# A change to a kernel

A Trainium2 kernel in raw Bass. Each change is traced through the code before it is run; then its result is given, and at the end why.

## The inputs

From the reference program:

~~~python
D_MODEL = 1024
BATCH = 1
SEQ = 256
DEPTH = 2
CHUNK = 64
PLE_DIM = 256
N_A = DEPTH // 2
N_B = DEPTH - N_A
POOL_WINDOWS = (2, 4, 8, 16)
N_POOL_GROUPS = len(POOL_WINDOWS)
POOL_GROUP_DIM = D_MODEL // N_POOL_GROUPS
POOL_WMAX = max(POOL_WINDOWS)
SB_HEADS = 16
SB_HEAD_DIM = D_MODEL // SB_HEADS
SB_SCALE = SB_HEAD_DIM ** -0.5
Q_BLOCK = 128
EPS = 1e-6
MLA_HEADS = 8
MLA_NOPE = 64
MLA_ROPE = 32
MLA_V = 64
MLA_QK = MLA_NOPE + MLA_ROPE
MLA_Q_RANK = 256
MLA_KV_RANK = 128
ROPE_THETA = 10000.0
MOBA_HEADS = 8
MOBA_HEAD_DIM = 64
MOBA_W = MOBA_HEADS * MOBA_HEAD_DIM
MOBA_BLOCK = 256
MOBA_TOPK = 3
MOBA_Q_CHUNK = 16
S5_GROUP = 16
S5_GROUPS = D_MODEL // S5_GROUP
S5_STATE = 64
S5_CHUNK = 128
DT_MIN = 1e-3
DT_MAX = 1e-1
D_FF = 4 * D_MODEL
N_EVEN = (DEPTH + 1) // 2
N_ODD = DEPTH // 2
IN_SIZES = [MLA_Q_RANK, MLA_KV_RANK, MLA_ROPE, MOBA_W, MOBA_W, MOBA_W]
IN_COLS = sum(IN_SIZES)
IN_SPLITS = [int(v) for v in np.cumsum(IN_SIZES)[:-1]]
def setup_inputs(seed=0):
    out = dict(first_inputs(seed))
    for name, value in second_inputs(seed + 1).items():
        if name != "x":
            out[name + "_2"] = value
    return out
def setup_inputs(seed=0):
    import zlib
    import numpy as np
    out = dict(_drawn_inputs(seed))
    spreads = {}
    factors = {'a_norm': 2.715,
     'a_scale': 3.822,
     'kv_norm': 5.144,
     'k_norm': 8.0,
     'b_norm': 5.034,
     'b_q_norm': 8.0,
     'mix_norm_g_2': 6.69,
     'g_cq_2': 8.0,
     'g_ckv_2': 8.0,
     'g_qn_mla_2': 8.0,
     'g_kn_mla_2': 8.0,
     'g_qn_moba_2': 8.0,
     'g_kn_moba_2': 8.0,
     'lam_re_2': 64.0,
     'lam_im_2': 34.816,
     'log_dt_2': 39.88,
     'b_re_2': 46.808,
     'b_im_2': 50.288,
     'c_re_2': 48.664,
     'c_im_2': 51.8,
     'ffn_norm_g_2': 8.0}
    for name, (base, spread) in spreads.items():
        noise = np.random.default_rng([zlib.crc32(name.encode()), seed]).standard_normal(out[name].shape)
        drawn = base * np.exp(spread * noise) if base else spread * noise
        out[name] = __import__('jax').numpy.asarray(drawn.astype(out[name].dtype))
    for name, factor in factors.items():
        out[name] = (out[name] * factor).astype(out[name].dtype)
    return out
~~~

## The kernel

This version passes the check below. Parts that the changes do not touch are left out, as marked.

~~~python
from contextlib import ExitStack
import concourse.bass as bass
from concourse import mybir
F32 = mybir.dt.float32
BF16 = mybir.dt.bfloat16
ALU = mybir.AluOpType
ACT = mybir.ActivationFunctionType
AX_X = mybir.AxisListType.X
P = 128
S, D = 256, 1024
NT = S // P
KC = D // P
EPS = 1e-6
WINDOWS = (2, 4, 8, 16)
RING = 5
# ... lines 16 to 18 left out
MH, MQK, MNOPE, MROPE = 8, 96, 64, 32
G, GI, GP = 64, 16, 64
L = 8
NC = S // L
FB = 8
# ... lines 24 to 38 left out
def constants():
# ... lines 40 to 62 left out
        pool[:, g, 256:384] = m[P:, P:]
# ... lines 64 to 70 stand in the diff
            bank = self.banks[self.turn % len(self.banks)]
            self.turn += 1
        q = len(self.bank)
        assert name not in self.at, name
# ... lines 75 to 85 stand in the diff
            u.add((stage, nb, t), freed_by)
# ... lines 87 to 133 left out
    for kind in ("moba", "mla"):
# ... lines 135 to 167 left out
    u.banks, u.turn = [4, 5, 6, 7], 0
# ... lines 169 to 186 left out
    u.banks, u.turn = list(range(8)), 4
# ... lines 188 to 218 left out
    for name, reader in (("inject", ("inject", 3)), ("taps", ("fir", 3)), ("readout", ("state_out", 3))):
# ... lines 220 to 226 left out
def mlp_loads(w, add, cols, layer):
    w1, w2 = w["w_ff1_2"][layer], w["w_ff2_2"][layer]
    for i in range(FB + 2):
        if i < FB:
            add(("f1", layer, i), [(0, cols(w1, 512 * i, 512 * i + 512))], (("f1", layer, i), 0, 1))
        if layer == 0 and i == 1:
            add("rawB", [(1024 * n, w[b][0].rearrange("g p i -> g (p i)")) for n, b in
                         enumerate(("b_re_2", "b_im_2", "b_re_2"))], ("bcT", 3))
            add("rawC", [(GP * n, w[c][0]) for n, c in enumerate(("c_re_2", "c_im_2", "c_re_2"))], ("bcT", 7))
# ... lines 236 to 248 stand in the diff
    blocks = loads(w)
    slot = {name: n % RING for n, (name, _, _) in enumerate(blocks)}
    landed = {}
    for n, (name, parts, _) in enumerate(blocks):
        before = landed[blocks[n - RING][0]] if n >= RING else 0
        landed[name] = before + 16 * len(parts)
    done = u.done
    with ExitStack() as ctx:
# ... lines 257 to 260 left out
        ps = [ctx.enter_context(nc.psum_tensor(f"bank{i}", [P, 512], F32)) for i in range(8)]
# ... lines 262 to 265 left out
        work = sb("work", [P, 12288])
# ... lines 267 to 291 left out
        gain_gi = sb("gain_gi", [P, G])
        log_dt = sb("log_dt", [G, 2])
        block_landed = [sem(f"block_landed{i}") for i in range(RING)]
# ... lines 295 to 311 left out
        chunked = [sem("chunked_a"), sem("chunked_b")]
# ... lines 313 to 316 left out
        def weights(name, k, n, at=0):
            return ring[:, slot[name], at:at + k * n].rearrange("p (k n) -> p k n", k=k)
        def tok(at, n=D):
# ... lines 320 to 323 left out
        q_tok, k_tok, v_tok, z_tok = (tok(2048 * n) for n in range(4))
# ... lines 325 to 340 left out
        probsT = aux[:, 4352:5504].rearrange("p (b n) -> p b n", b=3)
# ... lines 342 to 344 left out
        taps = aux[:, 5120:6144]
# ... lines 346 to 364 left out
# ... lines 365 to 381 stand in the diff
                    if name == "rawC":
                        dst = ring[0:rows, slot[name], 0:3072].rearrange("p (o r c) -> p r o c", o=GI, r=3)[:, at // GP]
# ... lines 384 to 406 stand in the diff
                    if ready:
                        ready(k)
                    for cc in range(2):
                        c = 2 * k + cc
                        if c < chunks:
                            for t in range(NT):
                                last = pe.transpose(b[0:width, cc * S + t * P:cc * S + t * P + P],
                                                    src[:, t, c * width:(c + 1) * width], ident)
                    last.then_inc(pe_done, 1)
            def product(stage, nb, name, stationary, k_chunks, width=512, turned_by=None, at=0):
                weights_here(name)
                wv = weights(name, k_chunks, width if at is None else width, 0) if at == 0 else at
# ... lines 419 to 425 stand in the diff
                    last.then_inc(pe_done, 1)
# ... lines 427 to 438 stand in the diff
                    for t in range(NT):
# ... lines 440 to 451 stand in the diff
# ... lines 452 to 488 left out
            turn("b", x, ready=x_gated(0))
# ... lines 490 to 501 stand in the diff
# ... lines 502 to 510 left out
                    pe.matmul(b[:, S:S + P], bf[:, 0, :], bf[:, 1, :], start=False, stop=False,
                              skip_group_check=True).then_inc(pe_done, 1)
# ... lines 513 to 519 stand in the diff
                    pe.matmul(b[:, S:S + P], tneg, sps[:, n % 3, S:S + P], start=False, stop=True,
                              skip_group_check=True).then_inc(pe_done, 1)
# ... lines 522 to 553 left out
            for kind in ("moba", "mla"):
# ... lines 555 to 557 left out
# ... lines 558 to 564 stand in the diff
# ... lines 565 to 598 left out
            def mlp(layer, ready):
                turn(("ffn", layer), x, ready=ready)
                acc = [ps[k] for k in range(4)]
                for i in range(FB + 2):
# ... lines 603 to 619 left out
                    if i >= 2:
# ... lines 621 to 623 left out
                        for t in range(NT):
                            for nb in range(2):
# ... lines 626 to 632 left out
                                if n == FB - 1:
                                    last.then_inc(pe_done, 1)
# ... lines 635 to 641 stand in the diff
                        last = pe.transpose(b[:, (q % 8) * G:(q % 8) * G + G],
                                            pw[:, q, :, :].rearrange("p r c -> p (r c)"), ident[0:G, 0:G])
                    last.then_inc(pe_done, 1)
                for k in range(8):
# ... lines 646 to 650 left out
                    for i in range(8):
# ... lines 652 to 654 left out
                        last = pe.transpose(b[:, i * G:(i + 1) * G], v[:, n, GP * swapped:GP * swapped + P],
# ... lines 656 to 670 stand in the diff
                                     readout[:, g, 0:L, :].rearrange("p k o -> p (k o)"),
# ... lines 672 to 683 stand in the diff
                    last = pe.transpose(b[:, g * NC:(g + 1) * NC], xg[:, f].rearrange("p j i -> p (j i)"),
                                        ident[0:NC, 0:NC])
                last.then_inc(pe_done, 1)
# ... lines 687 to 701 left out
            for n in range(4):
# ... lines 703 to 706 left out
                for fl in range(2):
# ... lines 708 to 710 left out
                    for k in range(L):
# ... lines 712 to 718 stand in the diff
# ... lines 719 to 725 left out
                last.then_inc(pe_done, 1)
            for n in range(4):
                b = begin(("state_outT", n))
                emptied(("state_out", 2 * (n // 2) + 1))
# ... lines 730 to 750 stand in the diff
                act.activation(dst, b[:, :] if src is None else src, func, scale=scale).then_inc(act_emptied, 1)
            def turned_out(stage, pairs, units=(1, 3), width=P):
                for k in units:
# ... lines 754 to 763 left out
# ... lines 764 to 773 stand in the diff
                             1.0 if m is None else rstd[:, m, t:t + 1], func)
            act.dma_start(x[:, :, :], w["x"].rearrange("b (t p) n -> p (b t) n", p=P)).then_inc(x_landed, 16)
            act.dma_start(cst[:, :], w["tables"]).then_inc(tables_landed, 16)
            act.dma_start(vrows[:, :], w["vecs"]).then_inc(vecs_landed, 16)
# ... lines 778 to 786 stand in the diff
# ... lines 787 to 798 left out
            def gate(name):
                b = filled(name)
# ... lines 801 to 813 stand in the diff
                tokens_out("k", nb, k_tok, 1)
# ... lines 815 to 822 left out
            for i in range(NH + 3):
# ... lines 824 to 830 stand in the diff
                if 2 <= i < NH + 2:
                    n = i - 2
                    b = filled(("loga", n))
                    act.activation(sticks[:, n % 3, :], b[:, 0:384], ACT.Exp).then_inc(act_emptied, 1)
# ... lines 835 to 838 left out
            for nb in range(2):
# ... lines 840 to 851 stand in the diff
# ... lines 852 to 862 left out
            for n, kind in enumerate(("moba", "mla")):
                moba = kind == "moba"
                tq, tk = turned_qk[kind]
                for which, dst, name in (("q", tq, "qn_" + kind), ("k", tk, "kn_" + kind)):
                    turned_out(which + kind, [(dst, name, True)], units=(1,) if moba else (1, 3),
# ... lines 868 to 876 stand in the diff
                                   accum_out=den[:, n, i, 1:2]).then_inc(act_emptied, 1)
            turned_out("o2", [(hT, None, False)])
            def mlp(layer, m):
# ... lines 880 to 896 stand in the diff
                    if layer == 0 and i == 1:
                        for k in range(3):
                            q = min(8, 20 - 8 * k)
                            copy_out(("powT", k), powT[:, 8 * k:8 * k + q, :].rearrange("p q g -> p (q g)"),
                                     bank(("powT", k))[:, 0:q * G])
# ... lines 902 to 921 stand in the diff
                b = filled(("inject", n))
                act.activation(states[:, 0, 1:NC + 1, 16 * n:16 * n + 16], b[:, :].rearrange("p (g c) -> p c g", g=16),
                               ACT.Copy).then_inc(act_emptied, 1)
            for n in range(4):
                copy_out(("injectx", n), states[:, 1, 1 + 8 * n:9 + 8 * n, :].rearrange("p c g -> p (c g)"))
            for n in range(4):
                b = filled(("state_out", n))
# ... lines 929 to 935 stand in the diff
                for t in range(NT):
                    gate((("gate", hh), 0, t))
# ... lines 938 to 954 stand in the diff
                    for n, (dst, name, one) in enumerate(pairs):
# ... lines 956 to 959 left out
                        for cc in range(min(2, chunks - 2 * k)):
                            c = 2 * k + cc
                            ins = dve.tensor_scalar(dst[0:width, c, :], b[0:width, cc * S:cc * S + S],
# ... lines 963 to 985 stand in the diff
                for t in range(NT):
                    b = filled(("mixed", nb, t))
                    emptied(("za", nb, t))
                    dve.tensor_tensor(h[:, t, nb * 512:(nb + 1) * 512], b[:, :], z_tok[:, t, nb * 512:(nb + 1) * 512],
                                      ALU.mult).then_inc(dve_emptied, 1)
# ... lines 991 to 995 left out
            def gate_in(name, t, nb, other, free):
# ... lines 997 to 1000 left out
# ... lines 1001 to 1007 stand in the diff
                dve.tensor_tensor(xs, xs, s, ALU.add).then_inc(x_updated, 1)
# ... lines 1009 to 1014 left out
            def norm_heads(buf, n, width):
                sq = squares[:, 0:n * width].rearrange("p (n c) -> p n c", n=n)
                k = headnorms[0] = headnorms[0] + 1
# ... lines 1018 to 1024 stand in the diff
            emptied(("k", 1, 1))
# ... lines 1026 to 1030 left out
            emptied(("zb", 1, 1))
# ... lines 1032 to 1038 stand in the diff
                    k = (i - 3) // 4
                    b = filled(("stick_out", k))
                    hv, zv = (a[:, :, 256 * k:256 * k + 256].rearrange("p t (n d) -> p n t d", d=HD) for a in (h, z_tok))
                    dve.tensor_tensor(hv, b[:, :].rearrange("p (n t d) -> p n t d", n=4, t=NT), zv, ALU.mult)\
                        .then_inc(dve_emptied, 1)
# ... lines 1044 to 1087 left out
            for n, kind in enumerate(("moba", "mla")):
# ... lines 1089 to 1093 left out
                for i in range(MH + 3):
# ... lines 1095 to 1102 left out
                    if i >= 3 and (i - 3) % 4 == 3:
# ... lines 1104 to 1107 left out
                        at = (512 if moba else 0) + 256 * k
# ... lines 1109 to 1116 left out
            def s5_powers():
                tau = 2 * np.pi
                c1 = 6.28125
                c2 = float(np.float32(np.round((tau - c1) * 2 ** 20) / 2 ** 20))
# ... lines 1121 to 1128 stand in the diff
                link(dve.tensor_scalar(lam[:, 10, :], lam[:, 4, :], 0.5 * np.pi, None, ALU.add))
                for a, o in ((lam[:, 4, :], lam[:, 6, :]), (lam[:, 10, :], lam[:, 7, :])):
# ... lines 1131 to 1135 left out
                    link(dve.scalar_tensor_tensor(out=o, in0=turns, scalar=-c3, in1=o, op0=ALU.mult, op1=ALU.add))
# ... lines 1137 to 1144 stand in the diff
                dve.tensor_tensor(es, e, sn, ALU.mult)
# ... lines 1146 to 1182 left out
            def s5_inputs():
                sgn = const("sgn")[:, 0:1]
                for k in range(8):
                    b = filled(("bcT", k))
                    dst = (Bs, Bx, Cs, Cx)[k // 2][:, 8 * (k % 2):8 * (k % 2) + 8, :].rearrange("p i g -> p (i g)")
                    if k < 4:
                        dve.tensor_copy(dst, b[:, :]).then_inc(dve_emptied, 1)
# ... lines 1190 to 1196 stand in the diff
                dve.tensor_tensor(m2, Bx, fi, ALU.mult)
                link(dve.tensor_tensor(m3, Bs, fi, ALU.mult))
# ... lines 1199 to 1211 stand in the diff
                bs, bx = (v[:, :, gs].rearrange("p i g -> p g i").unsqueeze(2).broadcast_to([P, 8, L, GI])
                          for v in (Bs, Bx))
                m1, m2 = (v[:, 0:1024].rearrange("p (g j i) -> p g j i", g=8, j=L) for v in (t1, t2))
# ... lines 1215 to 1227 stand in the diff
                                  .broadcast_to([P, L, 8, GI]), ALU.mult).then_inc(dve_emptied, 1)
            def mlp(layer, m):
                turned_out(("ffn", layer), [(hT, f"ffn{layer}", False)])
                means(m)
                for i in range(FB + 2):
# ... lines 1233 to 1239 stand in the diff
# ... lines 1240 to 1247 left out
                for t in range(NT):
                    for nb in range(2):
                        b = filled(("acc", layer, 2 * t + nb))
                        xs = x[:, t, nb * 512:(nb + 1) * 512]
# ... lines 1252 to 1272 stand in the diff
                                  gain_gi[:, 16 * n:16 * n + 16].unsqueeze(2).broadcast_to([P, 16, NC]),
                                  ALU.mult).then_inc(dve_emptied, 1)
# ... lines 1275 to 1277 left out
            for c in range(2, NC):
                before, now = states[:, :, c - 1, :], states[:, :, c, :]
# ... lines 1280 to 1286 left out
            for n in range(4):
# ... lines 1288 to 1292 left out
                ins.then_inc(dve_emptied, 1)
            for n in range(4):
                b = filled(("state_outT", n))
                yv = ybuf[:, 4 * (n // 2):4 * (n // 2) + 4, :].rearrange("p c s -> p (c s)")\
                    .rearrange("p (n j) -> p n j", j=L)[:, :, 4 * (n % 2):4 * (n % 2) + 4]
                dve.tensor_tensor(yv, yv, b[:, :].rearrange("p (j n) -> p n j", j=4), ALU.add).then_inc(dve_emptied, 1)
            for hh in range(2):
                for t in range(NT):
                    gate_in((("gate", hh), 0, t), t, hh, bank((("val", hh), 0, t))[:, :], (("val", hh), 0, t))
# ... lines 1302 to 1340 stand in the diff
                          for v in (Cs, Cx))
# ... lines 1342 to 1355 stand in the diff
# ... lines 1356 to 1390 left out
~~~

## The check

Each version is built for the chip and then run in the instruction-level simulator with its race detector on. The run must end, and the outputs must be finite and agree with the reference within bounds. A version can fail by a data race, a semaphore race, a deadlock, NaN or inf, wrong values, a read of memory that it has not written, or a refusal by the build. The simulator fills memory that was never written with NaN and refuses most reads of bytes that still belong to an earlier tile.

## Change 1, to the kernel above

~~~diff
--- before.py
+++ after.py
@@ -64,7 +64,7 @@
     return c, pool.reshape(P, NPOOL)
 class Units:
     def __init__(self):
-        self.at, self.bank, self.before, self.act, self.dve = {}, [], [], [], []
+        self.at, self.bank, self.before, self.by, self.count = {}, [], [], [], []
         self.last, self.turn, self.banks = {}, 0, list(range(8))
     def add(self, name, freed_by, bank=None):
         if bank is None:
@@ -75,11 +75,13 @@
         self.at[name] = q
         self.bank.append(bank)
         self.before.append(self.last.get(bank))
-        self.act.append((self.act[-1] if q else 0) + ("a" in freed_by))
-        self.dve.append((self.dve[-1] if q else 0) + ("v" in freed_by))
+        self.by.append(freed_by)
+        self.count.append(self.by.count(freed_by))
         self.last[bank] = q
     def done(self, name):
         return self.at[name] + 1
+    def emptied(self, name):
+        return self.count[self.at[name]]
 def gemm(u, stage, blocks, freed_by):
     for nb in range(blocks):
         for t in range(NT):
@@ -236,13 +238,6 @@
         if i >= 2:
             add(("f2", layer, i - 2), [(0, w2[512 * (i - 2):512 * (i - 2) + 512, :].rearrange("(k p) n -> p k n", p=P))],
                 ("f2", (FB - 1) * layer + i - 2) if i - 2 < FB - 1 else ("acc", layer, 3))
-class Reader:
-    def __init__(self, eng):
-        self.eng, self.seen = eng, {}
-    def need(self, semaphore, value):
-        if value > self.seen.get(semaphore.name, 0):
-            self.eng.wait_ge(semaphore, value)
-            self.seen[semaphore.name] = value
 def program(nc, w, out):
     import numpy as np
     u = plan()
@@ -365,17 +360,16 @@
         block = ctx.enter_context(nc.Block())
         @block.sync
         def _(sp):
-            r = Reader(sp)
             stores = {"inject": w_stored, "readout": v_stored, "taps": t_stored}
             for n, (name, parts, _) in enumerate(blocks):
                 if n >= RING:
                     reader = blocks[n - RING][2]
                     if reader[0] == "f2":
-                        r.need(f2_done, reader[1] + 1)
+                        sp.wait_ge(f2_done, reader[1] + 1)
                     else:
-                        r.need(pe_done, done(reader))
+                        sp.wait_ge(pe_done, done(reader))
                 if name[0] in stores:
-                    r.need(stores[name[0]], 16 * 8)
+                    sp.wait_ge(stores[name[0]], 16 * 8)
                 for at, src in parts:
                     rows, cols = src.shape[0], src.shape[1] * (src.shape[2] if len(src.shape) > 2 else 1)
                     dst = ring[0:rows, slot[name], at:at + cols]
@@ -384,23 +378,25 @@
                     elif len(src.shape) > 2:
                         dst = dst.rearrange("p (k n) -> p k n", k=src.shape[1])
                     sp.dma_start(dst, src).then_inc(block_landed[slot[name]], 16)
-            r.need(dve_emptied, u.dve[u.at[("acc", 1, 3)]])
+            sp.wait_ge(dve_emptied, u.emptied(("acc", 1, 3)))
             sp.dma_start(out.rearrange("b (t p) n -> p (b t) n", p=P), x[:, :, :]).then_inc(out_stored, 16)
             sp.wait_ge(out_stored, 16)
         @block.tensor
         def _(pe):
-            r = Reader(pe)
             def begin(name):
                 before = u.before[u.at[name]]
-                if before is not None:
-                    r.need(act_emptied, u.act[before])
-                    r.need(dve_emptied, u.dve[before])
+                if before is not None and u.by[before] == "a":
+                    pe.wait_ge(act_emptied, u.count[before])
+                elif before is not None:
+                    pe.wait_ge(dve_emptied, u.count[before])
                 return bank(name)
             def emptied(name):
-                r.need(act_emptied, u.act[u.at[name]])
-                r.need(dve_emptied, u.dve[u.at[name]])
+                if u.by[u.at[name]] == "a":
+                    pe.wait_ge(act_emptied, u.emptied(name))
+                else:
+                    pe.wait_ge(dve_emptied, u.emptied(name))
             def weights_here(name):
-                r.need(block_landed[slot[name]], landed[name])
+                pe.wait_ge(block_landed[slot[name]], landed[name])
             def turn(stage, src, units=range(4), width=P, chunks=8, ready=None):
                 for k in units:
                     b = begin(("T", stage, k))
@@ -419,7 +415,7 @@
                 for t in range(NT):
                     b = begin((stage, nb, t))
                     for k in range(k_chunks):
-                        if turned_by:
+                        if turned_by and t == 0 and k % 2 == 0:
                             emptied(("T", turned_by, k // 2))
                         last = pe.matmul(b[:, 0:width], stationary[:, k, t * P:(t + 1) * P], wv[:, k, :],
                                          start=(k == 0), stop=(k == k_chunks - 1))
@@ -427,12 +423,12 @@
             def x_has(stage):
                 return lambda k: emptied((stage, k // 2, 1))
             def x_gated(before):
-                return lambda k: r.need(x_updated, before + (2 if k < 2 else 4))
-            r.need(tables_landed, 16)
-            r.need(vecs_landed, 16)
+                return lambda k: pe.wait_ge(x_updated, before + (2 if k < 2 else 4))
+            pe.wait_ge(tables_landed, 16)
+            pe.wait_ge(vecs_landed, 16)
             b = begin("vec")
             pe.transpose(b[:, 0:NVEC], vrows[:, :], ident[0:NVEC, 0:NVEC]).then_inc(pe_done, 1)
-            r.need(p_landed, 32)
+            pe.wait_ge(p_landed, 32)
             for l in range(2):
                 b = begin(("pT", l))
                 for cc in range(2):
@@ -440,12 +436,12 @@
                         last = pe.transpose(b[:, cc * S + t * P:cc * S + t * P + P],
                                             p_tok[:, l, t, cc * P:(cc + 1) * P], ident)
                 last.then_inc(pe_done, 1)
-            r.need(x_landed, 16)
+            pe.wait_ge(x_landed, 16)
             turn("a", x)
             for stage in ("u", "za"):
                 for nb in range(2):
                     product(stage, nb, (stage, nb), hT, KC, turned_by="a")
-            r.need(pools_landed, 16)
+            pe.wait_ge(pools_landed, 16)
             for g in range(4):
                 b = begin(("pool", g))
                 emptied(("u", g // 2, 1))
@@ -490,12 +486,12 @@
             for stage in ("k", "v"):
                 for nb in range(2):
                     product(stage, nb, (stage, nb), hT, KC, turned_by="b")
-            turn("k", k_tok, ready=lambda k: r.need(heads_normed, 1))
+            turn("k", k_tok, ready=lambda k: pe.wait_ge(heads_normed, 1))
             for stage in ("q", "zb"):
                 for nb in range(2):
                     product(stage, nb, (stage, nb), hT2, KC, turned_by="b")
-            turn("q", q_tok, ready=lambda k: r.need(heads_normed, 2))
-            r.need(masks_ready, 4)
+            turn("q", q_tok, ready=lambda k: pe.wait_ge(heads_normed, 2))
+            pe.wait_ge(masks_ready, 4)
             for i in range(NH + 3):
                 if i < NH:
                     b = begin(("logits", i))
@@ -513,7 +509,7 @@
                 if 2 <= i < NH + 2:
                     n = i - 2
                     b = bank(("loga", n))
-                    r.need(sp_ready, n + 1)
+                    pe.wait_ge(sp_ready, n + 1)
                     pe.matmul(b[:, 0:S], tneg, sps[:, n % 3, 0:S], start=False, stop=False, skip_group_check=True)
                     pe.matmul(b[:, P:S], allneg[:, :], sps[:, n % 3, S:S + P], start=False, stop=False,
                               skip_group_check=True)
@@ -558,7 +554,7 @@
                 for which, src, normed in (("q", qb if moba else qm, 3 if moba else 4),
                                            ("k", kb if moba else km, 6 if moba else 5)):
                     turn(which + kind, src, units=range(2 if moba else 4), width=P if moba else MQK,
-                         ready=lambda k: r.need(heads_normed, normed))
+                         ready=lambda k: pe.wait_ge(heads_normed, normed))
                 for i in range(MH + 3):
                     if i < MH:
                         b = begin(("scores", kind, i))
@@ -635,7 +631,7 @@
                         if n < FB - 1:
                             last.then_inc(f2_done, 1)
             def s5_coefficients():
-                r.need(powers_ready, 1)
+                pe.wait_ge(powers_ready, 1)
                 for k in range(3):
                     b = begin(("powT", k))
                     for q in range(8 * k, min(8 * k + 8, 20)):
@@ -656,15 +652,15 @@
                                             ident[0:G, 0:G])
                     last.then_inc(pe_done, 1)
             def s5_chunk(f):
-                r.need(injects_made, f + 1)
+                pe.wait_ge(injects_made, f + 1)
                 for k in range(2):
                     b = begin(("wT", f, k))
                     for g in range(4):
                         last = pe.transpose(b[:, g * P:(g + 1) * P],
                                             inject[:, 4 * k + g, :, :].rearrange("p j i -> p (j i)"), ident)
                     last.then_inc(pe_done, 1)
-                r.need(pads_filled, f + 1)
-                r.need(readouts_made, f + 1)
+                pe.wait_ge(pads_filled, f + 1)
+                pe.wait_ge(readouts_made, f + 1)
                 b = begin(("taps", f))
                 for g in range(8):
                     last = pe.matmul(b[:, 0:P], pads[:, g * P:(g + 1) * P],
@@ -672,12 +668,12 @@
                                      start=(g == 0), stop=(g == 7))
                 last.then_inc(pe_done, 1)
             mlp(0, x_has("w_o"))
-            turn("mix1", h, ready=lambda k: r.need(h_normed, 2))
+            turn("mix1", h, ready=lambda k: pe.wait_ge(h_normed, 2))
             b = begin("gain_gi")
-            r.need(gain_rows_ready, 1)
+            pe.wait_ge(gain_rows_ready, 1)
             pe.transpose(b[:, 0:G], gain_rows[:, 1, :], ident[0:G, 0:G]).then_inc(pe_done, 1)
             for n in range(4):
-                r.need(regrouped_a if n < 2 else regrouped_b, 1)
+                pe.wait_ge(regrouped_a if n < 2 else regrouped_b, 1)
                 b = begin(("ug", n))
                 for g in range(16):
                     f = 16 * n + g
@@ -712,7 +708,7 @@
                         last = pe.matmul(dst[:, :, k:L], wt[:, (f % 4) * 8 + k, :], src[:, :, 0:L - k],
                                          start=(k == 0), stop=(k == L - 1), skip_group_check=True)
                 last.then_inc(pe_done, 1)
-            r.need(states_ready, 1)
+            pe.wait_ge(states_ready, 1)
             for n in range(4):
                 b = begin(("state_out", n))
                 half, part = n // 2, n % 2
@@ -730,21 +726,20 @@
                 for jj in range(4):
                     last = pe.transpose(b[:, jj * P:(jj + 1) * P], yc[:, n // 2, 4 * (n % 2) + jj, :], ident)
                 last.then_inc(pe_done, 1)
-            r.need(gelu_ready, 4)
+            pe.wait_ge(gelu_ready, 4)
             for hh in range(2):
                 for name in ("val", "gate"):
                     product((name, hh), 0, (name, hh), hT2, KC)
             mlp(1, x_gated(8))
         @block.scalar
         def _(act):
-            r = Reader(act)
             steps_done = [0]
             def link(ins):
                 steps_done[0] += 1
                 ins.then_inc(act_step, 1)
                 act.wait_ge(act_step, steps_done[0])
             def filled(name):
-                r.need(pe_done, done(name))
+                act.wait_ge(pe_done, done(name))
                 return bank(name)
             def copy_out(name, dst, src=None, scale=1.0, func=ACT.Copy):
                 b = filled(name)
@@ -764,10 +759,10 @@
                     ins.then_inc(act_emptied, 1)
             def squares_of_x(m):
                 for t in range(NT):
-                    r.need(ssq_ready, 2 * m + t)
+                    act.wait_ge(ssq_ready, 2 * m + t)
                     act.activation(junk[:, :], x[:, t, :], ACT.Square, accum_out=ssq[:, m, t:t + 1]).then_inc(ssq_ready, 1)
             def root(m):
-                r.need(rstd_ready, m + 1)
+                act.wait_ge(rstd_ready, m + 1)
             def tokens_out(stage, nb, dst, m=None, func=ACT.Copy, width=512):
                 for t in range(NT):
                     copy_out((stage, nb, t), dst[:, t, nb * width:(nb + 1) * width], bank((stage, nb, t))[:, 0:width],
@@ -778,9 +773,9 @@
             for l in range(2):
                 act.dma_start(p_tok[:, l], w["p"][l, 0].rearrange("(t p) n -> p t n", p=P)).then_inc(p_landed, 16)
             act.dma_start(aux[:, 2048:2048 + NPOOL], w["pools"]).then_inc(pools_landed, 16)
-            r.need(x_landed, 16)
+            act.wait_ge(x_landed, 16)
             squares_of_x(0)
-            r.need(gains_ready, 3)
+            act.wait_ge(gains_ready, 3)
             for l in range(2):
                 copy_out(("pT", l), pT[:, l, :, :].rearrange("p c s -> p (c s)"))
             turned_out("a", [(hT, "a_norm", False)])
@@ -801,13 +796,13 @@
                 n = sigs[0]
                 sigs[0] += 1
                 if n >= 2:
-                    r.need(x_updated, n - 1)
+                    act.wait_ge(x_updated, n - 1)
                 act.activation(sig[:, n % 2, :], b[:, :], ACT.Sigmoid).then_inc(act_emptied, 1)
             for nb in range(2):
                 for t in range(NT):
                     gate(("gate0", nb, t))
             turned_out("b", [(hT, "kv_norm", False), (hT2, "b_norm", False)])
-            r.need(x_updated, 4)
+            act.wait_ge(x_updated, 4)
             squares_of_x(1)
             root(1)
             for nb in range(2):
@@ -824,7 +819,7 @@
                 if i < NH:
                     b = filled(("logits", i))
                     if i >= 3:
-                        r.need(sp_ready, i - 2)
+                        act.wait_ge(sp_ready, i - 2)
                     link(act.activation(logs[:, i % 3, :], b[:, 0:384], ACT.Abs))
                     link(act.activation(logs[:, i % 3, :], logs[:, i % 3, :], ACT.Exp, scale=-1.0))
                     act.activation(logs[:, i % 3, :], logs[:, i % 3, :], ACT.Ln, bias=1.0).then_inc(logs_ready, 1)
@@ -840,12 +835,12 @@
                 for t in range(NT):
                     gate(("gate1", nb, t))
             turned_out("mix0", [(hT, "mix0", False)])
-            r.need(x_updated, 8)
+            act.wait_ge(x_updated, 8)
             squares_of_x(2)
             root(2)
             tokens_out("wc", 0, cbuf, 2, width=416)
             tokens_out("wq", 0, qb, 2)
-            r.need(lowr_ready, 1)
+            act.wait_ge(lowr_ready, 1)
             for nb in range(2):
                 for t in range(NT):
                     copy_out(("uq", nb, t), qm[:, t, nb * 384:(nb + 1) * 384], bank(("uq", nb, t))[:, 0:384],
@@ -868,9 +863,9 @@
                                width=P if moba else MQK)
                 for i in range(MH):
                     b = filled(("scores", kind, i))
-                    r.need(max_ready, MH * n + i + 1)
+                    act.wait_ge(max_ready, MH * n + i + 1)
                     if i >= 3:
-                        r.need(pe_done, done(("probsT", kind, i - 3)))
+                        act.wait_ge(pe_done, done(("probsT", kind, i - 3)))
                     act.activation(probs[:, i % 3, 0:P], b[:, 0:P], ACT.Exp, bias=nmax[:, n, i, 0:1],
                                    accum_out=den[:, n, i, 0:1])
                     act.activation(probs[:, i % 3, P:384], b[:, P:384], ACT.Exp, bias=nmax[:, n, i, 1:2],
@@ -880,17 +875,17 @@
                 turned_out(("ffn", layer), [(hT, f"ffn{layer}", False)])
                 squares_of_x(m)
                 if layer == 0:
-                    r.need(lam_landed, 48)
+                    act.wait_ge(lam_landed, 48)
                     act.activation(log_dt[:, 1:2], log_dt[:, 0:1], ACT.Exp).then_inc(dt_ready, 1)
-                    r.need(zr_ready, 1)
+                    act.wait_ge(zr_ready, 1)
                     act.activation(lam[:, 5, :], lam[:, 3, :], ACT.Exp).then_inc(exp_ready, 1)
-                    r.need(angle_ready, 1)
+                    act.wait_ge(angle_ready, 1)
                     act.activation(lam[:, 8:10, :], lam[:, 6:8, :], ACT.Sin).then_inc(sin_ready, 1)
                 for i in range(FB + 2):
                     if 1 <= i <= FB:
                         n = i - 1
                         if n >= 2:
-                            r.need(f2_done, (FB - 1) * layer + n - 1)
+                            act.wait_ge(f2_done, (FB - 1) * layer + n - 1)
                         for k in range(2):
                             copy_out(("fT", layer, n, k), hidT[:, n % 2, 2 * k:2 * k + 2, :].rearrange("p c s -> p (c s)"),
                                      func=ACT.Square)
@@ -902,20 +897,20 @@
                     if layer == 0 and i >= 2:
                         f = i - 2
                         if f:
-                            r.need(w_stored, 16 * f)
+                            act.wait_ge(w_stored, 16 * f)
                         for k in range(2):
                             copy_out(("wT", f, k), inject_T[:, 512 * k:512 * k + 512])
             mlp(0, 3)
-            r.need(dve_emptied, u.dve[u.at[("acc", 0, 3)]])
+            act.wait_ge(dve_emptied, u.emptied(("acc", 0, 3)))
             squares_of_x(4)
-            r.need(h_normed, 2)
-            r.need(v_stored, 16 * 8)
+            act.wait_ge(h_normed, 2)
+            act.wait_ge(v_stored, 16 * 8)
             for t in range(NT):
                 for half in range(2):
                     act.dma_start(xc[half][16 * t:16 * t + 16, :, :],
                                   h[:, t, 512 * half:512 * half + 512]).then_inc(chunked[half], 16)
             turned_out("mix1", [(hT, "mix1", False)])
-            r.need(chunked[1], 32)
+            act.wait_ge(chunked[1], 32)
             act.activation(xg[:, 32:64].rearrange("p g j i -> p j g i"),
                            xc[1].rearrange("p j (g i) -> p j g i", i=GI), ACT.Copy).then_inc(regrouped_b, 1)
             for n in range(4):
@@ -929,7 +924,7 @@
                 dst = yc[:, n // 2, :, 64 * (n % 2):64 * (n % 2) + 64].rearrange("p j (g o) -> p j g o", g=4)
                 act.activation(dst, b[:, :].rearrange("p (g j o) -> p j g o", g=4, j=L), ACT.Copy).then_inc(act_emptied, 1)
             for n in range(4):
-                r.need(dve_emptied, u.dve[u.at[("state_outT", 2 * (n // 2) + 1)]])
+                act.wait_ge(dve_emptied, u.emptied(("state_outT", 2 * (n // 2) + 1)))
                 act.activation(hT2[:, 2 * n:2 * n + 2, :], ybuf[:, 2 * n:2 * n + 2, :], ACT.Gelu_apprx_tanh)\
                     .then_inc(gelu_ready, 1)
             for hh in range(2):
@@ -938,17 +933,16 @@
             mlp(1, 5)
         @block.vector
         def _(dve):
-            r = Reader(dve)
             steps_done = [0]
             def link(ins):
                 steps_done[0] += 1
                 ins.then_inc(dve_step, 1)
                 dve.wait_ge(dve_step, steps_done[0])
             def filled(name):
-                r.need(pe_done, done(name))
+                dve.wait_ge(pe_done, done(name))
                 return bank(name)
             def emptied(name):
-                r.need(act_emptied, u.act[u.at[name]])
+                dve.wait_ge(act_emptied, u.emptied(name))
             def turned_out(stage, pairs, units=(0, 2), width=P, chunks=8):
                 for k in units:
                     b = filled(("T", stage, k))
@@ -963,23 +957,23 @@
                                                     gain(name, 0 if one else c, width), None, ALU.mult)
                     ins.then_inc(dve_emptied, 1)
             def means(m):
-                r.need(ssq_ready, 2 * m + 2)
+                dve.wait_ge(ssq_ready, 2 * m + 2)
                 dve.tensor_scalar(ms[:, m, :], ssq[:, m, :], 1.0 / D, EPS, ALU.mult, ALU.add).then_inc(ms_ready, 1)
             def add_to_x(stage, nb_at, nb, t):
                 b = filled((stage, nb, t))
                 xs = x[:, t, nb_at * 512:(nb_at + 1) * 512]
                 dve.tensor_tensor(xs, xs, b[:, :], ALU.add).then_inc(dve_emptied, 1)
             dve.memset(allneg[:, :], -1.0).then_inc(masks_ready, 1)
-            r.need(tables_landed, 16)
+            dve.wait_ge(tables_landed, 16)
             dve.tensor_copy(bf[:, 0, :], ident).then_inc(masks_ready, 1)
             dve.tensor_copy(bf[:, 1, :], const("mask_st")).then_inc(masks_ready, 1)
             dve.tensor_copy(bf[:, 2, :], const("mask_ts")).then_inc(masks_ready, 1)
             b = filled("vec")
             dve.tensor_copy(vcols[:, :], b[:, 0:NVEC]).then_inc(dve_emptied, 1)
-            r.need(dve_emptied, 1)
+            dve.wait_ge(dve_emptied, 1)
             for name, scale in (("q_norm", HD ** -0.5), ("qn_moba", HD ** -0.5), ("qn_mla", MQK ** -0.5)):
                 dve.tensor_scalar(gain(name), gain(name), scale, None, ALU.mult).then_inc(gains_ready, 1)
-            r.need(gains_ready, 3)
+            dve.wait_ge(gains_ready, 3)
             means(0)
             turned_out("a", [(hT, "a_norm", False)])
             for nb in range(2):
@@ -1001,7 +995,7 @@
                 ins = dve.tensor_tensor(s, s, other, ALU.mult)
                 if free:
                     ins.then_inc(dve_emptied, 1)
-                    r.need(dve_emptied, u.dve[u.at[free]])
+                    dve.wait_ge(dve_emptied, u.emptied(free))
                 else:
                     link(ins)
                 xs = x[:, t, nb * 512:(nb + 1) * 512]
@@ -1018,7 +1012,7 @@
                 link(dve.tensor_tensor(sq, buf, buf, ALU.mult))
                 link(dve.tensor_reduce(ssh[:, 0:n], sq, AX_X, ALU.add))
                 dve.tensor_scalar(msh[:, 0:n], ssh[:, 0:n], 1.0 / width, EPS, ALU.mult, ALU.add).then_inc(headms_ready, 1)
-                r.need(headr_ready, k)
+                dve.wait_ge(headr_ready, k)
                 dve.tensor_tensor(buf, buf, rsh[:, 0:n].unsqueeze(2).broadcast_to([P, n, width]), ALU.mult)\
                     .then_inc(heads_normed, 1)
             headnorms = [0]
@@ -1032,7 +1026,7 @@
             for i in range(NH + 3):
                 if i < NH:
                     b = bank(("logits", i))
-                    r.need(logs_ready, i + 1)
+                    dve.wait_ge(logs_ready, i + 1)
                     dve.scalar_tensor_tensor(out=sps[:, i % 3, :], in0=b[:, 0:384], scalar=0.0, in1=logs[:, i % 3, :],
                                              op0=ALU.max, op1=ALU.add).then_inc(sp_ready, 1)
                 if i >= 3 and (i - 3) % 4 == 3:
@@ -1121,8 +1115,8 @@
                 c3 = float(np.float32(tau - c1 - c2))
                 magic = 12582912.0
                 lr, li = lam[:, 0, :], lam[:, 1, :]
-                r.need(dt_ready, 1)
-                r.need(lam_landed, 48)
+                dve.wait_ge(dt_ready, 1)
+                dve.wait_ge(lam_landed, 48)
                 dt = log_dt[:, 1:2]
                 dve.tensor_scalar(lam[:, 3, :], lr, dt, None, ALU.mult).then_inc(zr_ready, 1)
                 link(dve.tensor_scalar(lam[:, 4, :], li, dt, 0.5, ALU.mult, ALU.mult))
@@ -1137,8 +1131,8 @@
                     ins = dve.tensor_scalar(o, o, 3.1415925, -3.1415925, ALU.min, ALU.max)
                     link(ins)
                 dve.tensor_copy(lam[:, 12, :], lam[:, 4, :]).then_inc(angle_ready, 1)
-                r.need(sin_ready, 1)
-                r.need(exp_ready, 1)
+                dve.wait_ge(sin_ready, 1)
+                dve.wait_ge(exp_ready, 1)
                 e, sn, co = lam[:, 5, :], lam[:, 8, :], lam[:, 9, :]
                 s2, es, es2, e1, cosv = (lam[:, n, :] for n in (12, 13, 14, 15, 16))
                 link(dve.tensor_tensor(s2, sn, sn, ALU.mult))
@@ -1190,7 +1184,7 @@
                     else:
                         dve.tensor_scalar(dst, b[:, :], sgn, None, ALU.mult).then_inc(dve_emptied, 1)
                 emptied(("powT", 2))
-                r.need(dve_emptied, u.dve[u.at[("bcT", 7)]])
+                dve.wait_ge(dve_emptied, u.emptied(("bcT", 7)))
                 fr, fi = (powT[:, q, :].unsqueeze(1).broadcast_to([P, GI, G]) for q in (18, 19))
                 m1, m2, m3 = (v[:, 0:1024].rearrange("p (i g) -> p i g", i=GI) for v in (t1, t2, work[:, 0:1024]))
                 dve.tensor_tensor(m1, Bs, fr, ALU.mult)
@@ -1199,13 +1193,13 @@
                 link(dve.tensor_tensor(Bs, m1, m2, ALU.add))
                 link(dve.tensor_tensor(m1, Bx, fr, ALU.mult))
                 dve.tensor_tensor(Bx, m1, m3, ALU.subtract).then_inc(inputs_scaled, 1)
-                r.need(inputs_scaled, 1)
+                dve.wait_ge(inputs_scaled, 1)
                 dve.tensor_copy(a8[:, 0, :], powT[:, 8, :])
                 dve.tensor_copy(a8[:, 1, :], powT[:, 17, :])
                 dve.tensor_scalar(a8[:, 2, :], powT[:, 17, :], -1.0, None, ALU.mult)
             def s5_inject(f):
                 if f:
-                    r.need(pe_done, done(("taps", f - 1)))
+                    dve.wait_ge(pe_done, done(("taps", f - 1)))
                 gs = slice(8 * f, 8 * f + 8)
                 ar, ai = (powT[:, q:q + 8, gs][:, ::-1, :].rearrange("p q g -> p g q").unsqueeze(3)
                           .broadcast_to([P, 8, L, GI]) for q in (0, 9))
@@ -1215,13 +1209,13 @@
                 dve.tensor_tensor(m1, ar, bs, ALU.mult)
                 link(dve.tensor_tensor(m2, ai, bx, ALU.mult))
                 dve.tensor_tensor(inject, m1, m2, ALU.add).then_inc(injects_made, 1)
-                r.need(pads_zeroed, 1)
+                dve.wait_ge(pads_zeroed, 1)
                 diagonal = work[:, 9856:9856 + 8 * 144].rearrange("p (g n) -> p g n", n=144)[:, :, 0:GI]
                 dve.tensor_copy(diagonal, Bs[:, :, gs].rearrange("p i g -> p g i")).then_inc(pads_filled, 1)
             def s5_taps(f):
                 b = filled(("taps", f))
                 if f:
-                    r.need(t_stored, 16 * f)
+                    dve.wait_ge(t_stored, 16 * f)
                 dve.tensor_tensor(taps.rearrange("p (k g o) -> p k g o", k=L, g=8),
                                   b[:, 0:P].rearrange("p (k o) -> p k o", k=L).unsqueeze(2).broadcast_to([P, L, 8, GI]),
                                   const("bmask").rearrange("p (g o) -> p g o", g=8).unsqueeze(1)
@@ -1233,7 +1227,7 @@
                     if i < FB:
                         for t in range(NT):
                             b = filled((("f1", layer, i), 0, t))
-                            r.need(rstd_ready, m + 1)
+                            dve.wait_ge(rstd_ready, m + 1)
                             dve.tensor_scalar(hid[:, i % 2, t, :], b[:, :], rstd[:, m, t:t + 1], 0.0, ALU.mult, ALU.max)\
                                 .then_inc(dve_emptied, 1)
                     if layer == 0:
@@ -1252,21 +1246,21 @@
                         dve.tensor_tensor(xs, xs, b[:, :], ALU.add).then_inc(dve_emptied, 1)
             mlp(0, 3)
             means(4)
-            r.need(gain_landed, 16)
+            dve.wait_ge(gain_landed, 16)
             dve.tensor_copy(gain_rows[:, 1, :].rearrange("p (j i) -> p j i", j=L),
                             gain_rows[:, 0, 0:GI].unsqueeze(1).broadcast_to([G, L, GI])).then_inc(gain_rows_ready, 1)
-            r.need(rstd_ready, 5)
+            dve.wait_ge(rstd_ready, 5)
             for t in range(NT):
                 dve.tensor_scalar(h[:, t, :], x[:, t, :], rstd[:, 4, t:t + 1], None, ALU.mult).then_inc(h_normed, 1)
             turned_out("mix1", [(hT, "mix1", False)])
-            r.need(chunked[0], 32)
+            dve.wait_ge(chunked[0], 32)
             dve.tensor_copy(xg[:, 0:32].rearrange("p g j i -> p j g i"),
                             xc[0].rearrange("p j (g i) -> p j g i", i=GI)).then_inc(regrouped_a, 1)
             b = filled("gain_gi")
             dve.tensor_copy(gain_gi[:, :], b[:, 0:G]).then_inc(dve_emptied, 1)
-            r.need(dve_emptied, u.dve[u.at["gain_gi"]])
-            r.need(w_stored, 16 * 8)
-            r.need(t_stored, 16 * 8)
+            dve.wait_ge(dve_emptied, u.emptied("gain_gi"))
+            dve.wait_ge(w_stored, 16 * 8)
+            dve.wait_ge(t_stored, 16 * 8)
             for n in range(4):
                 b = filled(("ug", n))
                 dve.tensor_tensor(ug[:, 16 * n:16 * n + 16, :], b[:, :].rearrange("p (g c) -> p g c", g=16),
@@ -1302,39 +1296,38 @@
             mlp(1, 5)
         @block.gpsimd
         def _(pool):
-            r = Reader(pool)
             pool.memset(half_neg[:, :], -0.5).then_inc(halves_ready, 1)
             pool.dma_start(gain_rows[:, 0, 0:GI], w["mix_norm_g_2"][1].rearrange("(g i) -> g i", i=GI))\
                 .then_inc(gain_landed, 16)
-            r.need(halves_ready, 1)
+            pool.wait_ge(halves_ready, 1)
             def root(m):
-                r.need(ms_ready, m + 1)
+                pool.wait_ge(ms_ready, m + 1)
                 pool.tensor_tensor(rstd[:, m, :], ms[:, m, :], half_neg[:, 0:NT], ALU.pow).then_inc(rstd_ready, 1)
             def head_root(k, n):
-                r.need(headms_ready, k)
+                pool.wait_ge(headms_ready, k)
                 pool.tensor_tensor(rsh[:, 0:n], msh[:, 0:n], half_neg[:, 0:n], ALU.pow).then_inc(headr_ready, 1)
             root(0)
             root(1)
             head_root(1, NT * NH)
             head_root(2, NT * NH)
             root(2)
-            r.need(lowms_ready, 2)
+            pool.wait_ge(lowms_ready, 2)
             pool.tensor_tensor(lowr[:, :], lowms[:, :], half_neg[:, 0:4], ALU.pow).then_inc(lowr_ready, 1)
             for k in range(3, 7):
                 head_root(k, NT * MH)
             root(3)
-            r.need(pe_done, done(("soft_out", "mla", 1)))
+            pool.wait_ge(pe_done, done(("soft_out", "mla", 1)))
             pool.dma_start(lam[:, 0, :], w["lam_re_2"][0]).then_inc(lam_landed, 16)
             pool.dma_start(lam[:, 1, :], w["lam_im_2"][0]).then_inc(lam_landed, 16)
             pool.dma_start(log_dt[:, 0:1], w["log_dt_2"][0].rearrange("(g a) -> g a", a=1)).then_inc(lam_landed, 16)
             pool.memset(pads, 0.0).then_inc(pads_zeroed, 1)
-            r.need(inputs_scaled, 1)
+            pool.wait_ge(inputs_scaled, 1)
             stored = 0
             for f in range(8):
                 gs = slice(8 * f, 8 * f + 8)
                 if f:
-                    r.need(pe_done, done(("taps", f - 1)))
-                    r.need(v_stored, 16 * f)
+                    pool.wait_ge(pe_done, done(("taps", f - 1)))
+                    pool.wait_ge(v_stored, 16 * f)
                 ar, ai = (powT[:, q:q + 9, gs].rearrange("p q g -> p g q").unsqueeze(3)
                           .broadcast_to([P, 8, L + 1, GI]) for q in (0, 9))
                 cs, cx = (v[:, :, gs].rearrange("p i g -> p g i").unsqueeze(2).broadcast_to([P, 8, L + 1, GI])
@@ -1342,14 +1335,14 @@
                 tmp = t3.rearrange("p (g k o) -> p g k o", g=8, k=L + 1)
                 pool.tensor_tensor(readout, ar, cs, ALU.mult).then_inc(pool_step, 1)
                 pool.tensor_tensor(tmp, ai, cx, ALU.mult).then_inc(pool_step, 1)
-                r.need(pool_step, 2 * f + 2)
+                pool.wait_ge(pool_step, 2 * f + 2)
                 pool.tensor_tensor(readout, readout, tmp, ALU.add).then_inc(readouts_made, 1)
-                r.need(readouts_made, f + 1)
+                pool.wait_ge(readouts_made, f + 1)
                 pool.dma_start(w["scratch_readout"][:, 1024 * f:1024 * f + 1024].rearrange("p (g n) -> p g n", g=8),
                                readout[:, :, 1:L + 1, :].rearrange("p g k o -> p g (k o)")).then_inc(v_stored, 16)
-                r.need(act_emptied, u.act[u.at[("wT", f, 1)]])
+                pool.wait_ge(act_emptied, u.emptied(("wT", f, 1)))
                 pool.dma_start(w["scratch_inject"][:, 1024 * f:1024 * f + 1024], inject_T).then_inc(w_stored, 16)
-                r.need(dve_emptied, u.dve[u.at[("taps", f)]])
+                pool.wait_ge(dve_emptied, u.emptied(("taps", f)))
                 pool.dma_start(w["scratch_taps"][:, 1024 * f:1024 * f + 1024], taps).then_inc(t_stored, 16)
             root(4)
             root(5)
~~~

### Trace

1. Hunks in order.
 - `Units`: cumulative `act`/`dve` lists become `by` (the `freed_by` string) and `count` (units so far with that same string); new `u.emptied(name)`.
 - Class `Reader` goes, and with it the skipping of waits already satisfied on an engine.
 - sync: `r.need` becomes `sp.wait_ge` on `f2_done`, `pe_done`, the three store semaphores and `dve_emptied`.
 - tensor: `begin` and `emptied` wait on one semaphore, chosen by `u.by`, not on both; `product` waits only for `t == 0 and k % 2 == 0`; the rest is direct waits.
 - scalar, vector, gpsimd: direct waits; `u.act[...]`/`u.dve[...]` become `u.emptied(...)`.
 No buffer, bank, shape or DMA changes.

2. Counts. Old: `self.act.append((self.act[-1] if q else 0) + ("a" in freed_by))`. New: `self.by.append(freed_by)` and then `self.by.count(freed_by)`. For units a, v, a, v, v the old act list is 1,1,2,2,2 and dve is 0,1,1,2,3; the new count is 1,1,2,2,3. For an "a" unit the new count equals the old act value, and for a "v" unit the old dve value. The append precedes the count, so the unit itself is included. They differ only if a string holds both letters, or neither.

3. Can a unit hold neither letter? `("logits", i)` is a candidate: the scalar engine reads it ending in `.then_inc(logs_ready, 1)` and the vector engine ends in `.then_inc(sp_ready, 1)`, so neither bumps an emptied semaphore. Its string would then contain neither "a" nor "v", and `begin` on a unit whose `before` is a logits unit would take the `elif` and wait for a meaningless count on `dve_emptied`. The next unit in that bank, though, is `("loga", n)`, whose PE code is `b = bank(("loga", n))` with no `begin`, guarded by `pe.wait_ge(sp_ready, n + 1)`. loga ends in `ACT.Exp).then_inc(act_emptied, 1)`, so a later `begin` there would see an "a" unit. The `add` lines for these are left out; the printed use (the same bank read as loga after logits) fits this, and no printed line waits on the emptying of a logits unit.

4. Can a unit hold both letters? That needs two increments, one per engine. Printed candidates: turned units are split, scalar `units=(1, 3)` and vector `units=(0, 2)`. `("b")` with two destinations increments once per unit on one engine. Scores are read by the maximum and by Exp, with the scalar engine waiting `max_ready` before its increment, so the act count covers both readers. Gate units are freed by Sigmoid (a), val units by the multiply (v). None printed is freed twice. The strings in the plan are left out.

5. Each use of `u.emptied` paired with a fixed semaphore, checked against the freeing line:
 - sp and act, `dve_emptied` with `("acc", 1, 3)` and `("acc", 0, 3)`: the vector engine's `dve.tensor_tensor(xs, xs, b[:, :], ALU.add).then_inc(dve_emptied, 1)`. v.
 - act, `("state_outT", ...)`: vector add into `yv`. v.
 - dve, `free` = `(("val", hh), 0, t)`: `ins.then_inc(dve_emptied, 1)`. v.
 - dve, `("bcT", 7)`, `"gain_gi"`: both vector. v.
 - pool, `("wT", f, 1)`: `copy_out` on scalar, with `act_emptied`. a. `("taps", f)`: vector, with `dve_emptied`. v.
 - vector `emptied(name)` always uses `act_emptied`. Printed names are `k`, `zb`, `za`, `powT` and, through `gate_in`, gate. `k` has a printed `tokens_out`, `powT` a printed `copy_out`, gate the Sigmoid: a. The scalar lines for `za` and `zb` are left out; the vector code waits on act for them and only then multiplies by `z_tok`, which fits a.
 No printed pairing is crossed, so none gives an unreachable target.

6. `begin` with one semaphore. Does the dropped one guard the bank? For `before` freed by "a", the old code also waited for every earlier "v" unit. Bank safety needs only the engine that last read the bank, and an older occupant was awaited by the `begin` of the unit in between. Logits/loga is guarded through `sp_ready`, scores through `max_ready`. The PSUM rule in the Trainium skill, that two engines must not touch one bank and quadrant together, is met by the remaining wait.

7. Does dropping the other semaphore lose an order on SBUF? Buffers with two writers or readers:
 - `hT` is written by both engines from `("T", stage, k)`; `product` asks each unit k // 2 = 0, 1, 2, 3 separately, so act (1,3) and dve (0,2) are both waited for.
 - `z_tok`, za then zb: the vector engine multiplies by it in mixed, then updates x with `.then_inc(x_updated, 1)`; PE waits through `x_gated(0)` before `turn("b")`, and scalar writes zb only after `filled`. Ordered.
 - `x`: `squares_of_x(1)`, `squares_of_x(2)` and `squares_of_x(4)` on scalar wait `x_updated` 4 and 8, or `dve_emptied` for acc; after `turn("a", x)`, PE waits `x_has` or `x_gated`.
 - `sps[:, i % 3]`: vector rewrites at i = 3 after `logs_ready` 4, which follows logits 3 on PE, issued after iteration 2 whose loga 0 read it. The Trainium skill states that matmuls complete in program order, so `pe_done` for logits 3 covers that read.
 - `taps` at aux 5120 overlaps `probsT` 4352:5504: the vector write waits `filled(("taps", f))`, later in PE order than every probsT read.
 - `hidT`: scalar waits `f2_done`, n = 2 giving 1, n = 7 giving 6. `yc`: PE waits `emptied(("state_out", 2 * (n // 2) + 1))`, an "a" unit, and scalar writes yc.
 Lines left out contain other buffers; what is printed keeps a direct wait for each data edge.

8. `product` with `t == 0 and k % 2 == 0`. With KC = 8, nb = 0, t = 0: k = 0, 2, 4, 6 wait for units 0 to 3. k = 1 uses unit 0, already waited for. t = 1 comes later on the same PE stream, with waits on semaphores that only grow. The skipped ones are redundant. A 4-chunk call would wait for units 0 and 1, enough for 4 chunks.

9. Zero waits. `Reader.need` skipped value 0. Now `act.wait_ge(ssq_ready, 2 * m + t)` at m = 0, t = 0 waits for 0, which is met at once. `begin` waits only when `before` exists, with a count of at least 1. Sigmoid waits start at n - 1 = 1.

10. Repeated waits, such as `sp.wait_ge(stores[...], 128)` for each block and `pe_done` on an already reached value, test values never cleared in the printed lines. DMA semaphores: `p_landed` 32, `lam_landed` 48 and `chunked` 32 are full totals. `w_stored` 16 * f: scalar waits it before overwriting `inject_T`, and pool issues store f only after wT f, so two stores are never in flight. `v_stored` has `pool.wait_ge(v_stored, 16 * f)` before the next; `t_stored` is waited by vector before it rewrites taps. No partial count can be met by mixed increments.

11. Remaining names: `r` disappears everywhere it was declared. A leftover `r.need` or `u.act` in an omitted line would break the build; none is expected.

12. Weighing. The riskiest piece is `begin` with one semaphore; it closes because each bank's last reader is the engine named by `u.by`, with the second readers ordered through `sp_ready` and `max_ready`. The residual risk is an unseen `freed_by` with two letters, or an unseen buffer that leaned on the dropped semaphore. The forecast is a pass.

Verdict before the run: it passes the check (chance of passing: 87 in 100).

### Result

The version failed with a data race.

~~~text
RaceCondition: Single-core race (core 0)
READ(work) without proper synchronization with prior op WRITE(work) which is DVE instruction #493, but this READ is only synchronized with DVE instructions through #492.
Prior Instruction I-5155 : DVE TensorScalarPtr wait:S[pe_done]>=299 out=[dt.float32@work_set+10752:[[12288, 128], [1, 256]]] in=[dt.float32@hT_set+512:[[2048, 128], [1, 256]], dt.float32@vcols_set+66:[[81, 128], [1, 1]], dt.float32@bank6_set:[[512, 128], [1, 256]]] op0=AluOpType.mult reverse0=False op1=AluOpType.add reverse1=False apply_transpose=False is_tensor_scalar_addr=False is_scalar_tensor_tensor=True is_tensor_tensor_scan=False negate_second_output=False 
Current Instruction I-5164 : DVE TensorTensor wait:S[pe_done]>=306 out=[dt.float32@work_set+10240:[[12288, 128], [8, 128], [1, 4]]] in=[dt.float32@work_set+10240:[[12288, 128], [8, 128], [1, 4]], dt.float32@bank5_set:[[512, 128], [1, 128], [128, 4]]] op=AluOpType.add  update:S[dve_emptied]++1
~~~

## Trying a fix

DVE I-5164, the in-place add for `("state_outT", 0)`, reads `work` 10240 to 11263. DVE I-5155, #493, wrote 10752 to 11007 from bank6 at `pe_done` 299, likely `("fir", 1)`. The reader is ordered only through #492. PE reaches 306 after `begin`, whose bank5 occupant is likely `("fir", 0)`, and `emptied(("state_out", 1))`. The old `emptied` also waited for `u.dve` there, which counted all four earlier fir units. The new `if u.by[u.at[name]] == "a"` branch drops that. Program order on DVE does not cover the read. A repair must order all fir writes before the adds; n = 2 and 3 have the same gap for `("fir", 3)`. One DVE wait before the loop covers both halves without restoring double waits in every `emptied`.

~~~diff
--- before.py
+++ after.py
@@ -1286,4 +1286,5 @@
                                                    in1=b[:, fl * S:(fl + 1) * S], op0=ALU.mult, op1=ALU.add)
                 ins.then_inc(dve_emptied, 1)
+            dve.wait_ge(dve_emptied, u.emptied(("fir", 3)))
             for n in range(4):
                 b = filled(("state_outT", n))
~~~

The preceding vector loop ends each unit with `ins.then_inc(dve_emptied, 1)`, so the count of `("fir", 3)` covers every fir write before any add. All counted increments are issued before the wait, and their matmuls precede state_out on PE, so no deadlock should arise. The later gates and `mlp(1, 5)` show direct waits. The remaining risk is a left-out line that leaned on a dropped wait, or a fir unit not freed by "v". Chance of passing: 86 in 100.

The patched version passed the check.

The run confirms that ordering the adds behind the fir units removes the race; it was not run on a chip. The wait cures the fault and keeps the change. For n = 0 and 1 it also waits for the second half's units. The bank occupants and the "v" string were inferred, because the lines that add the fir units to the plan are left out. "reads `work` 10240 to 11263" overstates: it takes four of every eight columns, up to 11259. "n = 2 and 3 have the same gap" is false for n = 3, whose `begin` likely waits for `("fir", 3)`.

## Why change 1 failed

The race detector's rule decides: off PE, an engine's own earlier write needs a semaphore path to its reader or an explicit drain between them. The passing code had no direct wait either; PE's cumulative count, handed back through `pe_done` to `filled(("state_outT", n))`, was that path. The Trainium skill's VectorE page agrees that DRAIN does not make such a read safe, but measures one intervening DVE op as removing staleness. Later fir ops likely stand between here, so harm on a chip is unlikely.

The trace in hindsight. Step 7 went wrong: "what is printed keeps a direct wait for each data edge". It listed `hT`, `z_tok`, `x`, `sps`, `taps`, `hidT` and `yc`, but never asked who wrote `ybuf` before `dve.tensor_tensor(yv, yv, b[:, :]` reads it in place. Step 5 named that add only for its `dve_emptied` increment.

Step 6 noticed that the old code "also waited for every earlier "v" unit", then weighed the loss only for banks. No step weighed a write that the vector engine itself reads back.

The printed add follows a loop that ends in `ins.then_inc(dve_emptied, 1)`, with only `filled` between. `u.banks, u.turn = list(range(8)), 4` suggests that `begin` covers no unit later than the one eight places earlier. Step 12's closing argument, which weighs `begin` and not the narrowed `emptied`, falls with step 7; the counts in step 2 hold.

To carry over. When a cumulative wait on two engines' counters is narrowed to one, list the orders that the dropped counter carried by way of another engine, including an engine's own earlier write that it reads back in place.
